# A change to a kernel

A Trainium2 kernel in raw Bass. Each change is traced through the code before it is run; then its result is given, and at the end why.

## The inputs

From the reference program:

~~~python
D_MODEL = 1024
BATCH = 1
SEQ = 512
DEPTH = 2
DEC_BATCH = 8
DEC_SEQ = 8
PAST_LEN = 2048
PAGE_SIZE = 128
N_A = DEPTH // 2
N_B = DEPTH - N_A
CONV_WIDTH = 31
D_FF = 4 * D_MODEL
PLE_DIM = 256
N_HEADS = 8
QK_NOPE = 128
QK_ROPE = 64
V_HEAD = 128
KV_LORA = 512
Q_LORA = 768
ROPE_THETA = 10000.0
Q_BLOCK = 128
EPS = 1e-6
SM_SCALE = (QK_NOPE + QK_ROPE) ** -0.5
kernel_name = 'yoco_conformer_mla_decoder_step'
_drawn_inputs = setup_inputs
def setup_inputs(seed: int = 0) -> dict:
    key = jax.random.key(seed)
    ks = iter(jax.random.split(key, 48))
    def nrm(shape, scale):
        return jax.random.normal(next(ks), shape, jnp.float32) * scale
    def gain(shape):
        return 1.0 + nrm(shape, 0.05)
    n_pages = PAST_LEN // PAGE_SIZE
    n_used = DEC_BATCH * n_pages
    n_phys = n_used + n_used // 4
    page_table = jax.random.permutation(next(ks), n_phys)[:n_used].reshape(DEC_BATCH, n_pages).astype(jnp.int32)
    return {
        'x_prompt': nrm((BATCH, SEQ, D_MODEL), 1.0),
        'x_sample': nrm((DEC_BATCH, DEC_SEQ, D_MODEL), 1.0),
        'state_conv': nrm((N_A, DEC_BATCH, CONV_WIDTH - 1, D_MODEL), 1.0),
        'cache_kv_latent': nrm((n_phys, PAGE_SIZE, KV_LORA), 1.0),
        'cache_k_rope': nrm((n_phys, PAGE_SIZE, QK_ROPE), 1.0),
        'page_table': page_table,
        'p_prompt': nrm((DEPTH, BATCH, SEQ, PLE_DIM), 1.0),
        'p_sample': nrm((DEPTH, DEC_BATCH, DEC_SEQ, PLE_DIM), 1.0),
        'norm_mix_pre': gain((DEPTH, D_MODEL)),
        'norm_mix_post': gain((DEPTH, D_MODEL)),
        'norm_ff_pre': gain((DEPTH, D_MODEL)),
        'norm_ff_post': gain((DEPTH, D_MODEL)),
        'conv_pw1': nrm((N_A, D_MODEL, 2 * D_MODEL), D_MODEL ** -0.5),
        'conv_dw': nrm((N_A, CONV_WIDTH, D_MODEL), CONV_WIDTH ** -0.5),
        'conv_dw_bias': nrm((N_A, D_MODEL), 0.01),
        'conv_ln_g': gain((N_A, D_MODEL)),
        'conv_ln_b': nrm((N_A, D_MODEL), 0.01),
        'conv_pw2': nrm((N_A, D_MODEL, D_MODEL), D_MODEL ** -0.5),
        'kv_in_norm': gain((D_MODEL,)),
        'w_dkv': nrm((D_MODEL, KV_LORA + QK_ROPE), D_MODEL ** -0.5),
        'kv_norm': gain((KV_LORA,)),
        'w_uk': nrm((KV_LORA, N_HEADS, QK_NOPE), KV_LORA ** -0.5),
        'w_uv': nrm((KV_LORA, N_HEADS, V_HEAD), KV_LORA ** -0.5),
        'w_dq': nrm((N_B, D_MODEL, Q_LORA), D_MODEL ** -0.5),
        'q_norm': gain((N_B, Q_LORA)),
        'w_uq': nrm((N_B, Q_LORA, N_HEADS * (QK_NOPE + QK_ROPE)), Q_LORA ** -0.5),
        'w_o': nrm((N_B, N_HEADS * V_HEAD, D_MODEL), (N_HEADS * V_HEAD) ** -0.5),
        'w_up': nrm((DEPTH, D_MODEL, D_FF), D_MODEL ** -0.5),
        'w_down': nrm((DEPTH, D_FF, D_MODEL), D_FF ** -0.5),
        'ple_proj': nrm((DEPTH, PLE_DIM, D_MODEL), PLE_DIM ** -0.5),
        'ple_gate': nrm((DEPTH, D_MODEL, D_MODEL), D_MODEL ** -0.5),
    }
def setup_inputs(seed=0):
    import zlib
    import numpy as np
    out = dict(_drawn_inputs(seed))
    spreads = {}
    factors = {'conv_dw_bias': 2.947, 'conv_ln_b': 6.042}
    for name, (base, spread) in spreads.items():
        noise = np.random.default_rng([zlib.crc32(name.encode()), seed]).standard_normal(out[name].shape)
        drawn = base * np.exp(spread * noise) if base else spread * noise
        out[name] = __import__('jax').numpy.asarray(drawn.astype(out[name].dtype))
    for name, factor in factors.items():
        out[name] = (out[name] * factor).astype(out[name].dtype)
    return out
~~~

## The kernel

This version passes the check below. Parts that the changes do not touch are left out, as marked.

~~~python
from contextlib import ExitStack
import numpy as np
import concourse.bass as bass
from concourse import mybir
F32 = mybir.dt.float32
F32R = mybir.dt.float32r
I32 = mybir.dt.int32
ACT = mybir.ActivationFunctionType
ALU = mybir.AluOpType
AX = mybir.AxisListType
P = 128
D = 1024
# ... lines 13 to 16 left out
NS, TQ = 8, 8
# ... lines 18 to 28 left out
NCH = FF // P // FC
PLE = 256
NH, DN, DR, DV = 8, 128, 64, 128
CL, QL = 512, 768
PAGES, PAGE = 16, 128
# ... lines 34 to 44 left out
        self.at = {k: n + 1 for n, k in enumerate(keys)}
# ... lines 46 to 52 left out
RAW0, DENSE0, UNIT0, UNITS = {}, {}, {}, {}
# ... lines 54 to 80 left out
DENSE = [(g, k, j) for g, (k, j) in enumerate(KIND) if k not in ("cache", "uv")]
PART0, PART_AT = [], []
# ... lines 83 to 95 left out
TILES = {p: [(h, j, t) for g in groups for h in range(2) for j in g for t in range(slab_tiles(p, j))]
# ... lines 97 to 101 left out
def used_by():
    last = {}
    for p, tiles in TILES.items():
        for n, (_, j, t) in enumerate(tiles):
# ... lines 106 to 108 left out
        for at, (kind, c, n) in enumerate(FF_UNITS):
            s, q = divmod(n, 2) if kind == "U" else (n // 4, n % 4 // 2)
            last[DENSE0[p] + FF_SLABS.index((kind, c, s)), q] = UNIT0[p] + at + 1
    for c in range(NCH):
        for n in range(8):
            last[DENSE0["mlp1"] + 4 * c + n % 4 // 2, n % 2] = UNIT0["mlp1"] + 24 * c + n + 1
        for n in range(16):
            last[DENSE0["mlp1"] + 4 * c + 2 + n % 8 // 4, n % 4 // 2] = UNIT0["mlp1"] + 24 * c + 8 + n + 1
    return last
USED_BY = used_by()
LANDED = [16 * sum(PARTS[g % RING:g + 1:RING]) for g in range(len(PARTS))]
STATS = [("x0", KT), ("lv", KT), ("y0", KT), ("x1", KT), ("m0", KT), ("x2", KT), ("ck", CL // P), ("cq", QL // P),
# ... lines 121 to 154 left out
GAINS = [("mix_pre0", KT), ("mix_pre1", KT), ("mix_post0", KT), ("mix_post1", KT), ("ff_pre0", KT), ("ff_pre1", KT),
         ("ff_post0", KT), ("ff_post1", KT), ("dw_bias", KT), ("ln_g", KT), ("ln_b", KT), ("kv_in", KT),
         ("kv_norm", CL // P), ("q_norm", QL // P)]
# ... lines 158 to 166 left out
def unit_of(st, h, m):
# ... lines 168 to 174 left out
    return u0 + tiles_of(st).index((h, m))
def freed(u):
    return BANKS + u + 1
def decoder_step(nc, io):
    with ExitStack() as ctx:
        def sb(name, shape, dt=F32):
            return ctx.enter_context(nc.sbuf_tensor(name, shape, dt))
        def sem(name):
            return ctx.enter_context(nc.semaphore(name))
        PS = ctx.enter_context(nc.psum_tensor("bank", [P, 8, 512], F32))
        bank = [PS[:, i, :] for i in range(8)]
        X = sb("X", [P, KT, T])
        AH, AL = sb("AH", [P, KT, T], F32R), sb("AL", [P, KT, T], F32R)
# ... lines 188 to 191 left out
        BH, BL = sb("BH", [P, FC, T], F32R), sb("BL", [P, FC, T], F32R)
        Y = sb("Y", [P, KT, T])
        with nc.sbuf_tensor("HELD", [P, RING * SLOT + 2 * WRING * WPART], F32) as HELD:
            pass
        RAW = sb("RAW", [P, RING, SLOT])
        WH, WL = sb("WH", [P, WRING, WPART], F32R), sb("WL", [P, WRING, WPART], F32R)
        R1 = sb("R1", [P, 2, H])
        with nc.sbuf_tensor("LATENTS", [P, 4 * TP], F32) as LATENTS:
            pass
        R2 = sb("R2", [P, 2, H])
        acc, sq = sb("acc", [P, 2, H]), sb("sq", [P, 2, H])
        scaled, prod = sb("scaled", [P, 2, H]), sb("prod", [P, 2, H])
        root = sb("root", [P, 2, H])
        ident, ones = sb("ident", [P, P]), sb("ones", [P, P])
        gains = sb("gains", [P, NG])
        taps = sb("taps", [P, KT, CW])
        eps = sb("eps", [P, 1])
        tiny = sb("tiny", [P, 8])
        with nc.sbuf_tensor("MORE", [P, 5 * PLE + 4 * WPART], F32R) as MORE:
            pass
        S = sb("S", [P, 8064])
# ... lines 213 to 227 left out
        QLAT = S[:, 2880:4928].rearrange("p (s c q) -> p s c q", s=NS, c=4)
# ... lines 229 to 236 left out
        LATS = LATENTS[:, :].rearrange("p (c h s t) -> p c h s t", c=4, h=NH, s=NS)
# ... lines 238 to 249 left out
        hi_done, lo_done, pe_read_raw = sem("hi_done"), sem("lo_done"), sem("pe_read_raw")
        unit_done, bank_free = sem("unit_done"), sem("bank_free")
        consts, ones_set, vecs, x_in = sem("consts"), sem("ones_set"), sem("vecs"), sem("x_in")
# ... lines 253 to 259 left out
        SG = NS // 2 * (CW - 1)
# ... lines 261 to 267 left out
        def copied(n):
            return (y_copied_a, BY_ACT.index(n) + 1) if n in BY_ACT else (y_copied_v, n - sum(a < n for a in BY_ACT) + 1)
# ... lines 270 to 310 left out
        SLABS = {n: s for n, s, *_ in PHASES}
        KR_STEP = 7
        SM = Order([("mask",), ("new_top",)] + [(w, j) for j in range(2) for w in ("top", "bias")] + [("sum", j) for j in range(2)])
        NSM = len(SM.at)
        UNITS2 = 2 * NS
        CHUNKS = 3
        OUTS = 3
        MERGES = 5
        Q4_PARTS = 18
        UNIT_PAGES = 8 * CL
        ROPES = [HELD[:, 4 * UNIT_PAGES:4 * UNIT_PAGES + 8 * DR], HELD[:, 4 * UNIT_PAGES + 8 * DR:4 * UNIT_PAGES + 16 * DR],
                 S[:, 2304:2816], S[:, 6720:7232]]
        def half_pages(u, s):
            a = (u + 1) % 4 * UNIT_PAGES + s * 4 * CL
            return HELD[:, a:a + 4 * CL]
        def unit_ropes(u):
            return ROPES[u % 4]
        kvt_done, kvt_used, key_halves = sem("kvt_done"), sem("kvt_used"), sem("key_halves")
        v_mm, v_used, uk_mm, uk_used, ql_mm, ql_used = (sem("v_mm"), sem("v_used"), sem("uk_mm"), sem("uk_used"),
                                                        sem("ql_mm"), sem("ql_used"))
        s_mm, s_masked, s_max, s_exp, s_rec, p_ready = (sem("s_mm"), sem("s_masked"), sem("s_max"), sem("s_exp"),
# ... lines 332 to 342 stand in the diff
            sem("new_mm"), sem("csn_set"), sem("sm_step"), sem("exp_done"), sem("spt_mm"),
            sem("spt_c"), sem("out_mm"), sem("lat_out"))
        out_done = sem("out_done")
        dve_step, dup_set, zeroed = sem("dve_step"), sem("dup_set"), sem("zeroed")
# ... lines 347 to 411 stand in the diff
                return RAW[:, g % RING, a:b]
            def free(g, i=0):
                kind, j = KIND[g - RING]
                if kind == "cache":
                    sp.wait_ge(unit_read, UNITS2)
                    return
                if kind == "uv":
                    sp.wait_ge(uv_mm, 4 * j + 4)
                    return
                if kind == "kvh":
                    sp.wait_ge(pe_read_raw, j + 1)
                sp.wait_ge(lo_done, PART0[DENSE0[kind] + j + 1])
            def dense(phase, w, kt, n, first=0):
                for j in range(SLABS[phase]):
# ... lines 426 to 430 left out
            def mlp(layer, phase):
                up = io["w_up"][layer].rearrange("(k p) (c n) -> p c k n", p=P, n=256)
                down = io["w_down"][layer].rearrange("(c k p) n -> p c k n", p=P, k=FC)
                g0, d0 = RAW0[phase], DENSE0[phase]
                with sp.Fori(0, NCH) as i:
                    for j in range(RING):
                        g = g0 + j
                        dst = slot(g, 0, WSLOT)
                        sp.wait_ge(lo_done, PART0[d0 + j - RING + 1] + 2 * RING * i)
                        sp.wait_ge(ones_set, 1)
                        if j < 2:
                            sp.dma_start(dst.rearrange("p (c k n) -> p c k n", c=1, k=KT),
                                         up[:, bass.ds(2 * i + j, 1)]).then_inc(landed[g % RING], 16)
                        else:
                            n = (j - 2) * 512
                            sp.dma_start(dst.rearrange("p (c k n) -> p c k n", c=1, k=FC),
                                         down[:, bass.ds(i, 1), :, n:n + 512]).then_inc(landed[g % RING], 16)
# ... lines 448 to 501 left out
            for j in range(3):
# ... lines 503 to 508 left out
                else:
                    for c in range(2):
                        sp.dma_start(slot(g, 0, KT * P).rearrange("p (k n) -> p k n", k=KT)[:, :, 64 * c:64 * c + 64],
                                     wk[:, :, CL:CL + DR]).then_inc(landed[g % RING], 16)
# ... lines 513 to 516 left out
            for j in range(6):
# ... lines 518 to 520 left out
                heads, e0, e1 = ((2 * j, 2 * j + 1), 0, DN) if j < 4 else (range(4 * (j - 4), 4 * (j - 4) + 4), DN, DN + DR)
# ... lines 522 to 524 left out
            for j in range(4):
                g = RAW0["kvh"] + j
# ... lines 527 to 535 left out
            sp.wait_ge(unit_read, UNITS2 - 2)
            dense("wo", io["w_o"][0], KT, 256)
            sp.wait_ge(unit_read, UNITS2)
# ... lines 539 to 589 left out
        def part_width(d):
            kt, n = slab_shape(*DENSE[d][1:])
            return kt, n // (PART0[d + 1] - PART0[d])
        def raw_part(d, q):
            g, kind, j = DENSE[d]
            if kind == "kvh":
# ... lines 596 to 599 left out
        spare = PART0[DENSE0["mlp1"]]
# ... lines 601 to 612 left out
        def split_part(t, d, q):
            room = part_room(t, PART0[d] + q)
            if DENSE[d][1] == "kvh":
# ... lines 616 to 618 left out
        def prev(order, key, back):
            n = order.at[key] - back
            return next((k for k, v in order.at.items() if v == n), None)
        def used_at(d, q):
            _, kind, j = DENSE[d]
            if kind == "kvh":
                return (v_mm, j + 1) if q else (kvt_done, 2 * j + 2)
            return unit_done, USED_BY[d, q]
        @block.scalar
        def _(act):
            def hi_part(w):
# ... lines 630 to 635 left out
                if DENSE[d][1] == "wo":
                    act.wait_ge(unit_read, UNITS2 - 1)
# ... lines 638 to 701 left out
            act.wait_ge(ones_set, 3)
# ... lines 703 to 1078 left out
            def kv_output(j):
# ... lines 1080 to 1083 left out
                nc.scalar.activation(kv_stage[0:n, 0:CL], bank[4][0:n, 0:CL], ACT.Copy).then_inc(kv_staged, 1)
                nc.scalar.activation(kv_stage[0:n, CL:CL + DR], bank[5][0:n, 0:DR], ACT.Copy).then_inc(kv_staged, 1)
# ... lines 1086 to 1099 left out
            def head_keys(hd):
                act.wait_ge(kvt_done, hd + 1)
                if hd:
                    act.wait_ge(s_mm, 4 * hd)
# ... lines 1104 to 1112 left out
            def pt(hd, qb):
                n = 4 * hd + qb
                act.wait_ge(pt_mm, n + 1)
                if qb == 0 and hd:
                    act.wait_ge(pv_mm, hd)
# ... lines 1118 to 1123 left out
            def head_out(hd):
                act.wait_ge(pv_mm, hd + 1)
# ... lines 1126 to 1161 left out
            def turned_weights(u):
                act.wait_ge(spt_mm, u + 1)
                if u:
                    act.wait_ge(unit_read, u)
# ... lines 1166 to 1170 left out
            nc.scalar.activation(CSN[0:64], bank[2][0:64, 0:CL], ACT.Copy).then_inc(csn_set, 1)
# ... lines 1172 to 1188 left out
            def output(n):
                act.wait_ge(y_turned, n + 1)
                if PIECES[n][0] == 4:
                    act.wait_ge(lo_done, PART0[DENSE0["gate1"] + 1])
# ... lines 1193 to 1208 left out
        def _(pool):
            def lo_part(w):
                d, q = PART_AT[w]
                pool.wait_ge(hi_done, w + 1)
                if DENSE[d][1] == "wo":
                    pool.wait_ge(unit_read, UNITS2 - 1)
                dst, src, hi = split_part(WL, d, q), raw_part(d, q), split_part(WH, d, q).bitcast(F32)
                pieces = 4 if w in SHORTEST_PARTS else 2 if w in SHORT_PARTS else 1
                for _ in range(pieces - 1):
# ... lines 1218 to 1220 left out
                nc.gpsimd.tensor_tensor(dst, src, hi, ALU.subtract).then_inc(lo_done, 1)
            def lo(d):
                for w in range(PART0[d], PART0[d + 1]):
                    lo_part(w)
            part = [PART0[DENSE0["pw2"] + 2]]
# ... lines 1226 to 1229 left out
            def add(st, h, m):
                pool.wait_ge(sq_done, SQ(st, h, m))
                src, dst = sq[:, SQ(st, h, m) % 2, :], gathered(st, h)
                if m == 0:
                    before = [k for k in SUMS[:SUMS.index((st, h))] if k[1] == h]
# ... lines 1235 to 1240 left out
            nc.gpsimd.memset(ones[:], 1.0 / D).then_inc(ones_set, 1)
            nc.gpsimd.memset(eps[:], EPS).then_inc(ones_set, 1)
            nc.gpsimd.memset(V[:, :, 0:CW - 1], 0.0).then_inc(ones_set, 1)
# ... lines 1244 to 1247 left out
            pool.wait_ge(lo_done, 2)
            lo(1)
            def gated_rows(m, h):
                pool.wait_ge(gate_sig, 2 * m + h + 1)
                if h == 0:
                    nc.gpsimd.tensor_tensor(V[:, m, CW - 1:CW - 1 + H], scaled[:, 0, :], prod[:, 0, :], ALU.mult)\
                        .then_inc(v_done, 1)
                    return
                nc.gpsimd.tensor_tensor(V[:, m, CW - 1 + H:VP], scaled[:, 1, 0:TP - H], prod[:, 1, 0:TP - H],
                                        ALU.mult).then_inc(v_done, 1)
                nc.gpsimd.tensor_tensor(
                    V[:, m, VP:VW].rearrange("p (s c) -> p s c", s=NS)[:, :, CW - 1:VSQ],
                    scaled[:, 1, TP - H:H].rearrange("p (s c) -> p s c", s=NS),
                    prod[:, 1, TP - H:H].rearrange("p (s c) -> p s c", s=NS), ALU.mult).then_inc(v_done, 1)
# ... lines 1262 to 1264 left out
            for m in range(KT):
# ... lines 1266 to 1272 left out
                if m < KT - 1:
                    gated_rows(m + 1, 0)
                    lo_part(PART0[m + 3])
                    gated_rows(m + 1, 1)
                    lo_part(PART0[m + 3] + 1)
# ... lines 1278 to 1405 left out
            for m in range(3, 6):
                add("cq", 1, m)
            lo_next(2)
            pool.wait_ge(ck_val, 8)
            nc.gpsimd.tensor_copy(CS[:, :, :], CK[:, :, TP:T]).then_inc(cs_done, 1)
            pool.wait_ge(cs_done, 1)
            nc.gpsimd.memset(KRZ[0][DR:P], 0.0).then_inc(key_halves, 1)
            pool.wait_ge(key_halves, 1)
            rest = part[0] + 20
            lo_next(PART0[DENSE0["kvh"]] + 2 - part[0])
            pool.wait_ge(lo_done, part[0])
            pool.wait_ge(rope_step, 4)
            nc.gpsimd.tensor_copy(KRZ[0][0:DR], KR[0:DR, 0:TP]).then_inc(key_halves, 1)
            pool.wait_ge(kv_turned, 5)
# ... lines 1420 to 1425 stand in the diff
                dst = Q4[1 if i else 0]
                for d in range(4):
                    for m in range(4):
                        a = (m + d) % 4
                        nc.gpsimd.tensor_copy(dst[32 * a:32 * a + 32, 4 * m:4 * m + 4], QLAT[32 * m:32 * m + 32, i])\
                            .then_inc(q4_staged, 1)
# ... lines 1432 to 1445 stand in the diff
                nc.gpsimd.tensor_copy(QS[:, 0:4, :], QLAT[:, i]).then_inc(qs_set, 1)
                for r in range(2):
                    nc.gpsimd.tensor_copy(QS[:, 4 + r, :], QRS[r][:, 64 * i:64 * i + 64]).then_inc(qs_set, 1)
                pool.wait_ge(q4_staged, Q4_PARTS * (i + 1))
# ... lines 1450 to 1455 stand in the diff
            for _ in range(3):
                pool.sem_inc(qs_set, 1)
            lo_next(rest - part[0])
            after_mixer("y1")
            mlp(1)
        @block.vector
        def _(dve):
            steps = [0]
            def link(ins):
                steps[0] += 1
                ins.then_inc(dve_step, 1)
                dve.wait_ge(dve_step, steps[0])
            def lo(v, h, m, src):
                dve.wait_ge(a_hi, A(v, h, m))
                g = gain_of[v]
                if g:
                    nc.vector.scalar_tensor_tensor(out=half(AL, m, h), in0=src, scalar=gain(g, m),
                                                   in1=half(AH, m, h).bitcast(F32), op0=ALU.mult, op1=ALU.subtract)\
# ... lines 1474 to 1477 left out
            def row(st, h):
                dve.wait_ge(sum_done, SUM(st, h))
                f = R1[:, h, :]
                if st in ("m0", "m1"):
                    link(nc.vector.tensor_tensor(acc[:, h, :], f, f, ALU.mult))
                    f = acc[:, h, :]
                link(nc.vector.tensor_tensor(R2[:, h, :], f, f, ALU.mult))
                nc.vector.tensor_tensor(root[:, h, :], bank[4 + h][:, 0:H], R2[:, h, :], ALU.mult).then_inc(row_step, 1)
            def rstd(st, h):
                dve.wait_ge(root_done, ROOT(st, h))
                if st in SCALED_BY_INPUT:
                    link(nc.vector.reciprocal(root[:, h, :], root[:, h, :]))
                    f = acc[:, h, :] if st in ("m0", "m1") else R1[:, h, :]
                    nc.vector.tensor_tensor(rstd_row(st, h), root[:, h, :], f, ALU.mult).then_inc(rstd_done, 1)
# ... lines 1492 to 1494 left out
            def update(st, h, post, v, first=0, last=KT + 1):
                def scaled_by_rstd(m):
                    if m >= 2:
                        dve.wait_ge(x_done, XU(st, h, m - 2))
                    nc.vector.scalar_tensor_tensor(out=scaled_tile_of(st, h, m), in0=half(Y, m, h), scalar=gain(post, m),
                                                   in1=rstd_row(st, h), op0=ALU.mult, op1=ALU.mult).then_inc(y_scaled, 1)
# ... lines 1501 to 1521 left out
            def weight_lo(w):
                d, q = PART_AT[w]
                dve.wait_ge(hi_done, w + 1)
                nc.vector.tensor_tensor(split_part(WL, d, q), raw_part(d, q), split_part(WH, d, q).bitcast(F32),
                                        ALU.subtract).then_inc(lo_done, 1)
            def scaled_rows(m, h):
                for t, buf in enumerate((scaled, prod)):
# ... lines 1529 to 1532 left out
                    nc.vector.tensor_tensor(buf[:, h, :], bank[n][:, 0:H], R1[:, h, :], ALU.mult).then_inc(bank_free, 1)
            def convolve(m, first, last):
# ... lines 1535 to 1538 left out
                for c in range(first, last):
                    dst, src, w = chain[c % 2], V[:, m, c:c + H], taps[:, m, c:c + 1]
                    if c == 0:
                        nc.vector.tensor_scalar(dst, src, w, gain("dw_bias", m), ALU.mult, ALU.add).then_inc(conv_step, 1)
                    elif c == 1:
                        nc.vector.tensor_scalar(dst, src, w, None, ALU.mult).then_inc(conv_step, 1)
                    else:
                        dve.wait_ge(conv_step, c - 1 + CWV * m)
                        nc.vector.scalar_tensor_tensor(out=dst, in0=src, scalar=w, in1=dst, op0=ALU.mult, op1=ALU.add)\
# ... lines 1548 to 1562 left out
            late = [0]
            def conv_late_taps(n):
                if late[0] == 0:
                    dve.wait_ge(history_copied, KT)
                for x in range(late[0], min(late[0] + n, KT * CW)):
                    m, c = divmod(x, CW)
                    w = taps[:, m, c:c + 1]
                    for part in range(2):
                        if part == 0:
                            run, src, out = bank[6][:, 0:TP - H], V[:, m, H + c:TP + c], Y[:, m, H:TP]
                        else:
                            run = bank[6][:, TP - H:H].rearrange("p (s t) -> p s t", s=NS)
                            src = V[:, m, VP:VW].rearrange("p (s c) -> p s c", s=NS)[:, :, c:c + TQ]
                            out = Y[:, m, TP:T].rearrange("p (s t) -> p s t", s=NS)
                        if 2 * x + part >= 2:
                            dve.wait_ge(conv_late, 2 * x + part - 1)
                        if c == 0:
                            nc.vector.tensor_scalar(run, src, w, gain("dw_bias", m), ALU.mult, ALU.add)\
                                .then_inc(conv_late, 1)
                        else:
                            nc.vector.scalar_tensor_tensor(out=run if c < CW - 1 else out, in0=src, scalar=w, in1=run,
                                                           op0=ALU.mult, op1=ALU.add).then_inc(conv_late, 1)
                late[0] += n
# ... lines 1586 to 1623 left out
            def scaled_tile(h, m):
# ... lines 1625 to 1627 left out
                nc.vector.tensor_tensor(z_slot(h, m), half(Y, m, h), rstd_row("lv", h), ALU.mult)\
# ... lines 1629 to 1644 left out
            def u_square(phase, c, n):
                at = (0 if phase == "ffa" else 4 * NCH) + 4 * c + n + 1
                ring = R1 if phase == "ffa" else RS
                dve.wait_ge(relu_done, at)
                dve.wait_ge(u_lo, at)
                nc.vector.tensor_tensor(prod[:, n % 2, :], ring[:, n % 2, :],
                                        bank[(UNIT0[phase] + FF_AT["U", c, n]) % BANKS][:, 0:H], ALU.mult)\
# ... lines 1652 to 1753 left out
            def mlp(layer):
                post, v, sty, stx, st = (f"mix_post{layer}", f"ff{layer}", f"y{layer}", f"x{2 * layer + 1}", f"m{layer}")
                u0, b0 = UNIT0[f"mlp{layer}"], UP * NCH * layer
                def u_square(c, n):
                    dve.wait_ge(relu_done, b0 + n + 1 + UP * c)
                    dve.wait_ge(u_lo, b0 + n + 1 + UP * c)
                    nc.vector.tensor_tensor(prod[:, n % 2, :], R1[:, n % 2, :], bank[(u0 + n) % BANKS][:, 0:H],
                                            ALU.mult).then_inc(bank_free, 1)
# ... lines 1762 to 1775 left out
                def embed(first, last):
                    evacuate(f"ple{layer}", lambda h, m: half(E, m, h), [(h, t) for h, _, t in TILES["ple0"]], first,
# ... lines 1778 to 1825 left out
            def gate(layer, first, last):
                for n, (h, m) in list(enumerate(GATE_ORDER))[first:last]:
                    dve.wait_ge(sig_done, 16 * layer + n + 1)
                    nc.vector.tensor_tensor(R1[:, n % 2, :], prod[:, n % 2, :], half(E, m, h), ALU.mult)\
# ... lines 1830 to 1862 left out
            link(nc.vector.tensor_tensor(KR, KR, r1, ALU.mult))
# ... lines 1864 to 1871 left out
            def ck_value(h):
                dve.wait_ge(rstd_done, RSTD("ck", h))
                for m in range(4):
                    nc.vector.scalar_tensor_tensor(out=half(CK, m, h), in0=half(CK, m, h), scalar=gain("kv_norm", m),
                                                   in1=rstd_row("ck", h), op0=ALU.mult, op1=ALU.mult).then_inc(ck_val, 1)
# ... lines 1877 to 1881 left out
            def cq_value(h, m):
                if h or m > 1:
                    dve.wait_ge(a_lo, A("cq", *((h, m - 2) if m > 1 else (0, m + 4))))
                nc.vector.scalar_tensor_tensor(out=bank[6 + m % 2][:, 0:H], in0=half(Y, m, h), scalar=gain("q_norm", m),
                                               in1=rstd_row("cq", h), op0=ALU.mult, op1=ALU.mult).then_inc(cq_scaled, 1)
# ... lines 1887 to 1909 left out
            def rotate(n, t):
                dve.wait_ge(rot_done, n + 1)
                for b, c0, c1 in ((6, 0, TP), (7, TP, T)):
                    nc.vector.tensor_tensor(flat["prod"][:, c0:c1], bank[b][:, 0:c1 - c0], SIN[:, c0:c1], ALU.mult)\
                        .then_inc(rope_step, 1)
                nc.vector.tensor_tensor(t, t, COS, ALU.mult).then_inc(rope_step, 1)
# ... lines 1916 to 1934 left out
            def head_values(hd):
                dve.wait_ge(v_mm, hd // 2 + 1)
                if hd:
                    dve.wait_ge(pv_mm, hd)
# ... lines 1939 to 1942 left out
            def head_uk(hd):
# ... lines 1944 to 1946 left out
                nc.vector.tensor_copy(ukT, bank[3][:, 0:CL]).then_inc(uk_used, 1)
            def head_latent(hd):
                dve.wait_ge(ql_mm, hd + 1)
                nc.vector.tensor_copy(QLAT.rearrange("p s c (h t) -> p c s h t", h=NH)[:, :, :, hd, :],
                                      bank[3][:, 0:256].rearrange("p (c s t) -> p c s t", c=4, s=NS))\
                    .then_inc(ql_used, 1)
            def top(hd, qb):
                n, c = 4 * hd + qb, 4 * (qb % 2)
                b = bank[4 + n % 2]
                dve.wait_ge(s_mm, n + 1)
# ... lines 1957 to 1961 left out
                nc.vector.tensor_scalar(tiny[:, c + 1:c + 2], tiny[:, c:c + 1], -SCALE, None, ALU.mult)\
                    .then_inc(s_max, 1)
            def norm(hd, qb):
                n, c = 4 * hd + qb, 4 * (qb % 2)
                dve.wait_ge(s_exp, n + 1)
                nc.vector.reciprocal(tiny[:, c + 3:c + 4], tiny[:, c + 2:c + 3]).then_inc(s_rec, 1)
                dve.wait_ge(s_rec, n + 1)
                w = (qb + 1) * P
                nc.vector.tensor_scalar(PB[n % 2][:, 0:w], PB[n % 2][:, 0:w], tiny[:, c + 3:c + 4], None,
                                        ALU.mult).then_inc(p_ready, 1)
            def head_out(hd):
                dve.wait_ge(a_hi, A("o", 0, hd))
                nc.vector.tensor_tensor(AL[:, hd, 0:TP], out_bank(hd)[:, 0:TP], AH[:, hd, 0:TP].bitcast(F32), ALU.subtract)\
                    .then_inc(a_lo, 1)
            def sample_ropes():
                for r in range(2):
                    dve.wait_ge(qrs_mm, r + 1)
                    nc.vector.tensor_copy(QRS[r].rearrange("p (s h t) -> p h s t", s=NS, h=NH),
# ... lines 1980 to 1985 stand in the diff
                    dup = DUP[e].rearrange("p (r a c) -> p a r c", r=2, a=4)
                    for a in range(4):
                        nc.vector.tensor_copy(dup[:, a], ident[:, DR * e:DR * e + DR].rearrange("p (r c) -> p r c", r=2))\
                            .then_inc(dup_set, 1)
                nc.vector.memset(KZ, 0.0).then_inc(zeroed, 1)
                nc.vector.memset(NMASK, NEG).then_inc(zeroed, 1)
                dve.wait_ge(zeroed, 2)
                for r in range(2):
                    rows = slice(32 * r, 32 * r + 32)
                    nc.vector.tensor_copy(KZ[rows, r, :], KR[rows, TP:T]).then_inc(dup_set, 1)
                nc.vector.tensor_copy(NMASK[:, 56:64], nmask).then_inc(dup_set, 1)
            def turn_pages(u, s):
                dve.wait_ge(*half_landed(u, s))
                if u >= 2:
                    dve.wait_ge(score_mm, u - 1)
                nc.vector.transpose(TURN[u % 2][:, 0:16, 128 * s:128 * s + 128].rearrange("p b (k j) -> p k b j", k=4),
                                    half_pages(u, s).rearrange("p (k b j) -> p k b j", k=4, b=16)).then_inc(keys_turned, 1)
            def turn_ropes(u):
                dve.wait_ge(*ropes_landed(u))
                nc.vector.transpose(TURN[u % 2][:, 16:18, 0:256].rearrange("p b (k j) -> p k b j", k=8),
                                    unit_ropes(u).rearrange("p (k b j) -> p k b j", k=8, b=2)).then_inc(keys_turned, 1)
# ... lines 2007 to 2018 left out
            def unit_top(u):
                i, j = divmod(u, 2)
                dve.wait_ge(score_mm, u + 1)
                step(nc.vector.tensor_reduce(col(TOP, j), all_scores(u), AX.XY, ALU.max))
                dve.wait_ge(sm_step, SM("top", j) + NSM * i)
                if j == 0:
                    step(nc.vector.tensor_scalar(nm(0), col(TOP, 0), col(TOP, 4), -SCALE, ALU.max, ALU.mult))
                else:
                    step(nc.vector.tensor_scalar(nm(j), col(TOP, j), -SCALE, nm(j - 1), ALU.mult, ALU.min))
            def unit_sum(u):
                i, j = divmod(u, 2)
# ... lines 2030 to 2032 left out
                else:
                    dve.wait_ge(sm_step, SM("sum", 0) + NSM * i)
                    step(nc.vector.tensor_scalar(total_of(j), total_of(j - 1), col(ALPHA, j), col(PSUMS, j),
                                                 ALU.mult, ALU.add))
            def gain_output(u):
                i, j = divmod(u, 2)
                dve.wait_ge(unit_read, u + 1)
                if j == 0:
                    nc.vector.tensor_copy(OUT, value_bank(u)[:, :]).then_inc(out_done, 1)
                else:
                    dve.wait_ge(out_done, 1 + OUTS * (i + 1))
                    nc.vector.scalar_tensor_tensor(out=OUT, in0=OUT, scalar=col(ALPHA, j), in1=value_bank(u)[:, :],
                                                   op0=ALU.mult, op1=ALU.add).then_inc(out_done, 1)
            def finish(i):
# ... lines 2047 to 2055 left out
                step(nc.vector.tensor_scalar(col(MERGE, 1), col(BOTH, 3), col(FACTOR, 1), None, ALU.mult))
                dve.wait_ge(merge_step, 3 + MERGES * i)
                step(nc.vector.tensor_scalar(col(MERGE, 2), col(BOTH, 1), col(FACTOR, 0), col(MERGE, 1),
                                             ALU.mult, ALU.add))
# ... lines 2060 to 2062 left out
                nc.vector.tensor_scalar(JOIN, TWICE, col(FACTOR, 0), col(MERGE, 3), ALU.mult, ALU.mult)\
# ... lines 2064 to 2080 left out
            dve.wait_ge(kvt_done, NH)
# ... lines 2082 to 2112 left out
            for i in range(NS):
                u, more = 2 * i, i < NS - 1
# ... lines 2115 to 2133 left out
            keep(NS - 1)
# ... lines 2135 to 2152 left out
        def _(pe):
# ... lines 2154 to 2158 left out
            def wpart(d, k, t):
                w = part_width(d)[1]
                q, c = divmod(t * P, w)
                a = k * w + c
                return tuple(part_room(t, PART0[d] + q)[:, a:a + P] for t in (WH, WL))
            def rows(src, k, h):
                return half(src[0], k, h), half(src[1], k, h)
            def ready(d, t, i=None):
                w = PART0[d] + t * P // part_width(d)[1] + 1
                pe.wait_ge(lo_done, w if i is None else w + 2 * RING * i)
            Asrc, Bsrc = (AH, AL), (BH, BL)
            def total(st, h):
                pe.wait_ge(acc_done, ACC(st, h, NT[st] - 1))
                before = [("lv", 1)] if (st, h) == ("x1", 0) else [k for k in SUMS[:SUMS.index((st, h))] if k[1] == h]
# ... lines 2173 to 2184 left out
            def product(phase, v, first=0, last=None, src=None):
                kt = part_width(DENSE0[phase])[0]
                for n, (h, j, t) in list(enumerate(TILES[phase]))[first:last]:
                    u, d = UNIT0[phase] + n, DENSE0[phase] + j
# ... lines 2189 to 2191 left out
                    for k in range(kt):
                        if v and n == [x[0] for x in TILES[phase]].index(h):
# ... lines 2194 to 2213 left out
            def product_by_rows(phase, v, units):
                h = TILES[phase][0][0]
                for k in range(KT):
                    pe.wait_ge(a_lo, A(v, h, k))
                    for n in range(units):
                        _, j, t = TILES[phase][n]
# ... lines 2220 to 2243 left out
            def pw1_units(m, h, first=0, last=2):
                for t in range(first, last):
                    pe.wait_ge(lo_done, 2 * m + t + 1)
# ... lines 2247 to 2280 left out
            pe.wait_ge(ones_set, 3)
# ... lines 2282 to 2534 left out
            def head_keys(hd):
                d, w, _ = head_slab(hd)
                pe.wait_ge(lo_done, PART0[d] + 1)
# ... lines 2538 to 2543 left out
                ins.then_inc(kvt_done, 1)
            def pair_values(hd, q):
                d, w, _ = head_slab(hd)
                w = (w + 1) % WRING
                pe.wait_ge(lo_done, PART0[d] + 2)
# ... lines 2549 to 2556 left out
                if q == 1:
                    ins.then_inc(v_mm, 1)
# ... lines 2559 to 2566 left out
            def head_latent(hd):
                pe.wait_ge(uk_used, hd + 1)
                if hd % 2:
                    pe.sem_inc(pe_read_raw, 1)
# ... lines 2571 to 2574 left out
            def head_scores(hd, qb):
# ... lines 2576 to 2586 left out
                nc.tensor.matmul(dst, QR[:, hd // 2, q], KRZ[hd % 2][:, 0:w], start=False, stop=True)\
                    .then_inc(s_mm, 1)
# ... lines 2589 to 2597 left out
            def head_out(hd):
# ... lines 2599 to 2605 left out
                ins.then_inc(pv_mm, 1)
# ... lines 2607 to 2620 left out
            def scores(j):
# ... lines 2622 to 2628 left out
                ins.then_inc(score_mm, 1)
# ... lines 2630 to 2635 left out
            def values(u):
# ... lines 2637 to 2645 left out
                ins.then_inc(unit_read, 1)
# ... lines 2647 to 2656 left out
            def sequence(i, e):
                pe.wait_ge(q4_set, i + 1)
                pe.wait_ge(out_done, OUTS * i + 1)
                pe.wait_ge(lat_out, i + 1)
                pe.wait_ge(keys_turned, 2 * CHUNKS * i + CHUNKS)
# ... lines 2662 to 2666 left out
                pe.wait_ge(keys_turned, 2 * CHUNKS * i + 2 * CHUNKS)
# ... lines 2668 to 2678 left out
                pe.wait_ge(qs_set, 3 * i + 3)
                new_keys([QS[:, c, :] for c in range(6)])
                pe.wait_ge(spt_c, 3 * i + 3)
                pe.sem_inc(seen, 1)
# ... lines 2683 to 2736 left out
            pe.wait_ge(swap_read, NS)
            product("wo", None, 0, 1)
            pe.wait_ge(out_done, OUTS * (NS + 1))
            pe.wait_ge(lat_out, NS + 1)
            give()
            product("wo", None, 1, 2)
            pe.wait_ge(lat_out, NS + 2)
# ... lines 2744 to 2811 left out
def kernel(**inputs):
# ... lines 2813 to 2815 left out
    arrays, io = {}, {}
# ... lines 2817 to 2819 left out
        io[name] = nc.dram_tensor(f"in_{name}", a.shape, mybir.dt.from_np(a.dtype), kind="ExternalInput").ap()
    arrays["in_consts"] = shape_constants()
    io["consts"] = nc.dram_tensor("in_consts", (P, 1600), F32, kind="ExternalInput").ap()
    for name, shape in _OUTS:
        io[name] = nc.dram_tensor(f"out_{name}", shape, F32, kind="ExternalOutput").ap()
# ... lines 2825 to 2827 left out
~~~

## The check

Each version is built for the chip and then run in the instruction-level simulator with its race detector on. The run must end, and the outputs must be finite and agree with the reference within bounds. A version can fail by a data race, a semaphore race, a deadlock, NaN or inf, wrong values, a read of memory that it has not written, or a refusal by the build. The simulator fills memory that was never written with NaN and refuses most reads of bytes that still belong to an earlier tile.

## Change 1, to the kernel above

~~~diff
--- before.py
+++ after.py
@@ -332,11 +332,11 @@
                                                         sem("s_rec"), sem("p_ready"))
         pt_mm, pt_used, pv_mm = sem("pt_mm"), sem("pt_used"), sem("pv_mm")
         table_in, keys_turned, score_mm, unit_read, q4_staged, csn_mm = (
-            [sem(f"table_in{e}") for e in range(2)], sem("keys_turned"), sem("score_mm"), sem("unit_read"), sem("q4_staged"),
+            sem("table_in"), sem("keys_turned"), sem("score_mm"), sem("unit_read"), sem("q4_staged"),
             sem("csn_mm"))
         ropes_in = [sem(f"ropes_in{k}") for k in range(4)]
         pages_in = [[sem(f"pages_in{k}{h}") for h in range(2)] for k in range(4)]
-        q4_set, qs_set, seen = sem("q4_set"), sem("qs_set"), sem("seen")
+        q4_set, qs_set, seen, rows_set, rows_read = sem("q4_set"), sem("qs_set"), sem("seen"), sem("rows_set"), sem("rows_read")
         swap_mm, swap_read, merge_step, merge_exp, fixed = (sem("swap_mm"), sem("swap_read"), sem("merge_step"),
                                                             sem("merge_exp"), sem("fixed"))
         new_mm, csn_set, sm_step, exp_done, spt_mm, spt_c, out_mm, lat_out = (
@@ -347,65 +347,16 @@
         uv_natural, uv_turned = sem("uv_natural"), sem("uv_turned")
         qrs_mm, qrs_c, uv_mm, y_turned, y_copied_v, y_copied_a = (sem("qrs_mm"), sem("qrs_c"), sem("uv_mm"),
                                                                   sem("y_turned"), sem("y_copied_v"), sem("y_copied_a"))
-        table = sb("table", [1, 2 * PAGES], I32)
+        table, rows_of, row_in_page = (sb(n, [P, NS], I32) for n in ("table", "rows_of", "row_in_page"))
         block = ctx.enter_context(nc.Block())
         def half_landed(u, s):
-            return pages_in[u % 4][s], 64 * (u // 4 + 1)
+            return pages_in[u % 4][s], 16 * (u // 4 + 1)
         def ropes_landed(u):
-            return ropes_in[u % 4], 128 * (u // 4 + 1)
+            return ropes_in[u % 4], 16 * (u // 4 + 1)
         def cache_loads(sp):
-            def load_table(i):
-                sp.dma_start(table[0:1, i % 2 * PAGES:(i % 2 + 1) * PAGES], io["page_table"][i:i + 1, :])                    .then_inc(table_in[i % 2], 16)
-            def pages_of(u):
-                i = u // 2
-                if u % 2 == 0:
-                    sp.wait_ge(table_in[i % 2], 16 * (i // 2 + 1))
-                    sp.wait_ge(ones_set, 1)
-                at = u % 4 * 8
-                pages = [sp.value_load(table[0:1, at + n:at + n + 1], min_val=0,
-                                       max_val=io["cache_kv_latent"].shape[0] - 1) for n in range(8)]
-                if u % 2 and i + 2 < NS:
-                    load_table(i + 2)
-                return pages
-            def load_latents(u, pages):
-                for n in range(8):
-                    dst = half_pages(u, n // 4).rearrange("p (a c) -> p a c", a=1)[:, :, n % 4 * CL:(n % 4 + 1) * CL]
-                    sp.dma_start(dst, io["cache_kv_latent"].rearrange("n p c -> p n c")[:, bass.ds(pages[n], 1)])\
-                        .then_inc(half_landed(u, n // 4)[0], 16)
-            def load_ropes(u, pages):
-                for n in range(8):
-                    dst = unit_ropes(u).rearrange("p (a c) -> p a c", a=1)[:, :, n * DR:(n + 1) * DR]
-                    sp.dma_start(dst, io["cache_k_rope"].rearrange("n p c -> p n c")[:, bass.ds(pages[n], 1)])\
-                        .then_inc(ropes_landed(u)[0], 16)
-            load_table(0)
-            load_table(1)
-            sp.wait_ge(ones_set, 1)
-            sp.wait_ge(lo_done, PART0[DENSE0["kvh"] + 4])
-            sp.wait_ge(pe_read_raw, 3)
-            pages = pages_of(0)
-            load_latents(0, pages)
-            sp.wait_ge(kvt_done, NH)
-            sp.wait_ge(v_mm, NH // 2)
-            load_ropes(0, pages)
-            pages = pages_of(1)
-            load_latents(1, pages)
-            load_ropes(1, pages)
-            pages = pages_of(2)
-            load_latents(2, pages)
-            late = pages_of(3)
-            sp.wait_ge(ones_set, 1)
-            sp.wait_ge(pe_read_raw, 4)
-            load_latents(3, late)
-            sp.wait_ge(s_mm, 4 * NH)
-            load_ropes(2, pages)
-            sp.wait_ge(pv_mm, NH)
-            load_ropes(3, late)
-            for u in range(4, UNITS2):
-                pages = pages_of(u)
-                sp.wait_ge(ones_set, 1)
-                sp.wait_ge(unit_read, u - 3)
-                load_latents(u, pages)
-                load_ropes(u, pages)
+            for n in range(PAGES):
+                sp.dma_start(table[8 * n:8 * n + 8, :], io["page_table"].rearrange("s (n o) -> n o s", o=1)[n]
+                             .broadcast_to((8, NS)), allow_slow_non_contiguous=True).then_inc(table_in, 16)
         @block.sync
         def _(sp):
             def slot(g, a, b):
@@ -1420,6 +1371,7 @@
             pool.wait_ge(key_halves, 2)
             nc.gpsimd.memset(KRZ[1][0:DR], 0.0).then_inc(key_halves, 1)
             pool.wait_ge(key_halves, 3)
+            nc.gpsimd.iota(row_in_page[:, :], [[0, NS]], base=0, channel_multiplier=1).then_inc(rows_set, 1)
             before = PART0[DENSE0["wo"]]
             lo_next(before - part[0])
             def stage_queries(i):
@@ -1432,14 +1384,48 @@
                     pool.wait_ge(q4_staged, Q4_PARTS * i + 4 * d + 4)
                 for r in range(2):
                     nc.gpsimd.tensor_copy(dst[:, 16 + r], QRS[r][:, 64 * i:64 * i + 64]).then_inc(q4_staged, 1)
+            early = [(0, "latents"), (0, "ropes"), (1, "latents"), (1, "ropes"), (2, "latents"), (3, "latents"), (2, "ropes"),
+                     (3, "ropes")]
+            order = early + [(u, w) for u in range(4, UNITS2) for w in ("latents", "ropes")]
+            def ROWS_READ(u, w):
+                return sum(2 if k == "latents" else 1 for _, k in order[:order.index((u, w)) + 1])
+            def load_latents(u):
+                i, j = divmod(u, 2)
+                for s in range(2):
+                    nc.gpsimd.indirect_dma_start(
+                        half_pages(u, s), None, io["cache_kv_latent"].rearrange("n (g k) c -> (n g) (k c)", g=8),
+                        bass.IndirectOffsetOnAxis(ap=rows_of[:, i:i + 1], axis=0),
+                        element_offset=(8 * j + 4 * s) * CL, engine_sem=rows_read).then_inc(half_landed(u, s)[0], 16)
+                pool.wait_ge(rows_read, ROWS_READ(u, "latents"))
+            def load_ropes(u):
+                i, j = divmod(u, 2)
+                nc.gpsimd.indirect_dma_start(
+                    unit_ropes(u), None, io["cache_k_rope"].rearrange("n (g k) c -> (n g) (k c)", g=8),
+                    bass.IndirectOffsetOnAxis(ap=rows_of[:, i:i + 1], axis=0),
+                    element_offset=8 * j * DR, engine_sem=rows_read).then_inc(ropes_landed(u)[0], 16)
+                pool.wait_ge(rows_read, ROWS_READ(u, "ropes"))
+            pool.wait_ge(rows_set, 3)
+            pool.wait_ge(lo_done, PART0[DENSE0["kvh"] + 4])
+            pool.wait_ge(pe_read_raw, 3)
+            load_latents(0)
+            pool.wait_ge(kvt_done, NH)
+            pool.wait_ge(v_mm, NH // 2)
+            load_ropes(0)
+            load_latents(1)
+            load_ropes(1)
+            load_latents(2)
+            pool.wait_ge(pe_read_raw, 4)
+            load_latents(3)
             pool.wait_ge(ql_used, NH)
             pool.wait_ge(qrs_c, 2)
             stage_queries(0)
             pool.wait_ge(q4_staged, Q4_PARTS)
             pool.sem_inc(q4_set, 1)
             pool.wait_ge(s_mm, 4 * NH)
+            load_ropes(2)
             stage_queries(1)
             pool.wait_ge(pv_mm, NH)
+            load_ropes(3)
             for i in range(1, NS):
                 if i > 1:
                     pool.wait_ge(new_mm, i)
@@ -1450,6 +1436,10 @@
                 pool.wait_ge(score_mm, 2 * i)
                 nc.gpsimd.tensor_copy(Q4[0], Q4[1]).then_inc(q4_set, 1)
                 if i < NS - 1:
+                    for u in (2 * i + 2, 2 * i + 3):
+                        pool.wait_ge(unit_read, u - 3)
+                        load_latents(u)
+                        load_ropes(u)
                     pool.wait_ge(q4_set, i + 1)
                     stage_queries(i + 1)
             pool.wait_ge(new_mm, NS)
@@ -1980,6 +1970,12 @@
                                           bank[r][:, 0:512].rearrange("p (h s t) -> p h s t", s=NS, h=NH))\
                         .then_inc(qrs_c, 1)
             def set_constants():
+                dve.wait_ge(rows_set, 1)
+                nc.vector.tensor_scalar(row_in_page[:, :], row_in_page[:, :], 7, None, ALU.bitwise_and).then_inc(rows_set, 1)
+                dve.wait_ge(table_in, 16 * PAGES)
+                dve.wait_ge(rows_set, 2)
+                nc.vector.scalar_tensor_tensor(out=rows_of[:, :], in0=table[:, :], scalar=8.0, in1=row_in_page[:, :],
+                                               op0=ALU.mult, op1=ALU.add).then_inc(rows_set, 1)
                 dve.wait_ge(kv_turned, 5)
                 dve.wait_ge(cs_done, 1)
                 for e in range(2):
~~~

### Trace

1. The diff, hunk by hunk.
- Hunk 1: `table_in` becomes one semaphore; `rows_set` and `rows_read` are new.
- Hunk 2: `table`, `rows_of`, `row_in_page` become [128, 8] int32. `half_landed` and `ropes_landed` count 16 per round instead of 64 and 128. `cache_loads` shrinks to 16 broadcast DMAs into `table`; the sync engine's page loads and their waits go.
- Hunk 3: a Pool `iota` into `row_in_page`, `rows_set` +1.
- Hunk 4: Pool indirect DMAs into `half_pages` (HELD) and `unit_ropes` (HELD, S), with `rows_read`, for units 0 to 3.
- Hunk 5: the loads of units 4 to 13 and on, inside the loop over `i`.
- Hunk 6: the Vector engine computes `rows_of` in `set_constants`.

2. `table`. DMA n writes partitions 8n to 8n+7 with `page_table[:, n]` along the free axis; n = 0 covers 0 to 7, n = 15 covers 120 to 127. All 128 partitions are written once. Sixteen DMAs share `table_in`, and the only wait is `16 * PAGES` = 256. Can different increments meet it? Only the full total reaches 256, so no.

3. `rows_set`. Pool's iota makes 1; the `bitwise_and` waits 1 and makes 2; the `scalar_tensor_tensor` waits 2 and 256 and makes 3; `pool.wait_ge(rows_set, 3)` precedes the first gather. Each increment waits for the one before it. Partition p holds `page_table[s, p // 8] * 8 + p % 8`, at most 159·8 + 7 = 1279, inside the 1280 rows of the view and exact in fp32. All operands are in SBUF from partition 0. The Trainium skill ("GPSIMD Engine Reference") gives `iota` and indirect DMA to this engine. On an int32 `bitwise_and` with the immediate 7 as the builder lowers it, the Trainium skill does not say; that stays a small risk.

4. What a gather fetches. A view row `(n g)` holds 16 tokens of 512 values. With `element_offset=(8 * j + 4 * s) * CL`, partition p reads tokens k = 8j+4s to 8j+4s+3 of group p % 8 of page p // 8. For (j, s) = (0,0), (0,1), (1,0), (1,1) k runs 0–3, 4–7, 8–11, 12–15: each cached token once. The ropes take k = 8j to 8j+7, so block k of the ropes matches block k of the latents on each partition. Cached tokens are only permuted, alike for both tensors. The last read ends at 12·512 + 2048 = 8192, the row's end. One DMA per half gives 16 per round, which matches the new counts.

5. `rows_read`. `load_latents(0)` issues two DMAs and waits 2; `load_ropes(0)` waits 3; then 5, 6, 8, 10, 11, 12, in the order of `early`, which is the order of the calls. Unit 4 waits 14 and 15; unit 15 ends at 12 + 12·3 = 48. Every wait is for the total issued so far, so none is ambiguous.

6. Loop coverage and deadlock. i = 1 loads units 4, 5; i = 6 loads 14, 15; i = 7 loads none. At i = 1 Pool waits `score_mm` 2, increments `q4_set` to 2, then waits `unit_read` 1 and 2, the values of units 0 and 1. PE needs `qs_set` 3 for sequence 0, and Pool issues those copies earlier in the same trip. `sequence(1)` needs `q4_set` 2, issued before the waits, and units 2, 3, loaded early. The placing of `values` in PE lies in lines left out. In the prologue, `pe_read_raw` 4 comes from `head_latent(7)`, which precedes `ql_used` 8, already waited on there. `lo_next(before - part[0])` issues the remaining kvh parts before Pool blocks on the new waits. The place of the call to `set_constants` is left out; it already waited `kv_turned` 5, which Pool passes just before the iota. No cycle shows in the printed lines.

7. Reuse of slots. Unit u overwrites the slot of unit u−4. `pool.wait_ge(unit_read, u - 3)` means units 0 to u−4 are read by PE; for u = 4 that is unit 0, for u = 15 unit 11. This is the wait the sync engine had. The waits for units 0 to 3 (`lo_done`, `pe_read_raw` 3 and 4, `kvt_done`, `v_mm`, `s_mm` 32, `pv_mm` 8) all stand before the same loads as before.

8. The waits that were not carried over. The removed block held `sp.wait_ge(ones_set, 1)` four times; these are met from the start and order no cache data. But the removed block also ran on the sync engine, and later lines of that engine remain: `sp.wait_ge(unit_read, UNITS2 - 2)` then `dense("wo", ...)`. Does anything the sync engine issues next rely on waits it no longer passes? `unit_read` 14 follows, through PE, the landing of units up to 13 and everything before. The slabs of `wo` go into RAW, which HELD overlies. Unit 14 sits in HELD slot 3, unit 15 in slot 0, each 4096 floats. Slots 1 and 2 (units 12, 13) are free at 14, and `free` waits `unit_read` 16 for kind "cache". These waits also cover the Pool loads, since a unit is read only after it has landed. What the sync engine issues between `cache_loads` and line 536, and the "uv" loads, are in lines left out.

9. Writes into HELD by another issuer. Unit 0 goes to HELD slot 1, over RAW bytes that sync DMAs wrote and ACT, Pool and PE read. Pool's `lo_done` wait covers its own reads, each of which waited `hi_done`, so ACT's reads and the landing too. `pe_read_raw` 3 covers PE up to pair 2, and slot 0 waits for 4. The rope slots in S and the tail of HELD follow `kvt_done`, `v_mm`, `s_mm`, `pv_mm`. Each is closed by the wait named.

10. Semaphore reuse on `pages_in` and `ropes_in`. The Trainium skill ("DMA: Bandwidth & Descriptors") warns that two DMAs in flight on one semaphore can fill each other's count. Unit 4 increments `ropes_in[0]` to 32 only after `unit_read` 1. PE's scores of unit 0 waited `keys_turned`, which follows `dve.wait_ge(*ropes_landed(0))`, so the second DMA is behind the wait for 16. The same chain holds for `pages_in`.

11. Neighbours and space. The iota touches only `row_in_page`. The Q4 copy stays in flight beside the gathers, on other bytes, and is waited by `q4_set`. `table` held 128 bytes per partition; the three new tensors hold 96. Each gather has 128 rows, few descriptors.

12. Weighing. No race, ambiguous wait, cycle or wrong index follows from the printed lines. The remaining risks, in order: a builder refusal of the int32 operations or of the gather's form, then a cycle through the unseen place of `set_constants`. The riskiest new access is the gather into a reused HELD slot, closed by `pool.wait_ge(unit_read, u - 3)`. The forecast is a pass.

Verdict before the run: it passes the check (chance of passing: 66 in 100).

### Result

The version failed with a data race.

~~~text
RaceCondition: Serialization hazard (Pool instruction with Q7 core 2 reading SBUF partitions 32-47 then Pool instruction with Q7 core 0 reading SBUF partitions 32-47): the earlier instruction completes at semaphore $210 >= 16 and engine Pool has only waited for $210 >= 0 when the current instruction issues; two Q7 cores both reading, or both writing, the same 16 SBUF partitions at the same time can corrupt data and hang the Pool engine (seen on trn2 hardware). Make the Pool engine wait for the earlier instruction's completion before it issues the current one.
Earlier instruction:
I-4676 :  PL DMACopy out=[dt.float32@HELD_set+6144:[[17408, 128], [1, 2048]]] in=[dt.float32@in_cache_kv_latent_set:[[8192, 1280], [1, 8192]], dt.int32@rows_of_set:[[8, 128], [1, 1]], R[Pool_last_index_4674]] queue=qPoolDynamic mode=Copy oob_is_err=True cce_op=AluOpType.bypass single_packet=False ant_dge_precooked=False  update:S[pages_in01]+=16 update:S[rows_read]++1
Current instruction:
I-4713 :  PL TensorCopy out=[dt.float32@S_set+258304:[[8064, 32], [1, 256]]] in=[dt.float32@S_set+260928:[[8064, 32], [1, 256]]]  update:S[q4_staged]++1
~~~

## Trying a fix

The earlier line is the gather into `HELD_set+6144`, `half_pages(0, 1)`: Q7 core 2 reads partitions 32-47 of `rows_of`. The current line is the m = 1, d = 0 copy of `stage_queries(0)`; 260928 = 32 · 8064 + 2880, so `QLAT[32 * m:32 * m + 32, i]` starts at partition 32 and core 0 reads 32-47. `rows_read` is waited, but the 16 belongs to `pages_in01`, the gather's completion, on which Pool has 0. The change moved these loads onto Pool and set this off. A repair can supply every gather's landing before the next quadrant copies. `ropes_in` and the loop's loads have the same gap, and `load_ropes(3)` lands unwaited before `stage_queries(2)`. Draining a list at the top of `stage_queries` covers all and keeps the gathers overlapping.

~~~diff
--- before.py
+++ after.py
@@ -1375,5 +1375,8 @@
             before = PART0[DENSE0["wo"]]
             lo_next(before - part[0])
+            in_flight = []
             def stage_queries(i):
+                while in_flight:
+                    pool.wait_ge(*in_flight.pop(0))
                 dst = Q4[1 if i else 0]
                 for d in range(4):
@@ -1397,4 +1400,5 @@
                         bass.IndirectOffsetOnAxis(ap=rows_of[:, i:i + 1], axis=0),
                         element_offset=(8 * j + 4 * s) * CL, engine_sem=rows_read).then_inc(half_landed(u, s)[0], 16)
+                    in_flight.append(half_landed(u, s))
                 pool.wait_ge(rows_read, ROWS_READ(u, "latents"))
             def load_ropes(u):
@@ -1404,4 +1408,5 @@
                     bass.IndirectOffsetOnAxis(ap=rows_of[:, i:i + 1], axis=0),
                     element_offset=8 * j * DR, engine_sem=rows_read).then_inc(ropes_landed(u)[0], 16)
+                in_flight.append(ropes_landed(u))
                 pool.wait_ge(rows_read, ROWS_READ(u, "ropes"))
             pool.wait_ge(rows_set, 3)
~~~

Each gather issued is waited at its full count before the next copies that start at partition 32, 64 or 96. Each semaphore is drained before its slot's next gather, so the counts 16 to 64 stay unambiguous, and a landing needs no other engine, so no cycle arises. The opposite order is covered by the `q4_staged` waits. The main risk is a second fault hidden behind this one, in the sync engine's left-out loads or later slot reuse. Chance of passing: 72 in 100.

The patched version passed the check.

The pass confirms that landing waits before `stage_queries` are enough under this check; the patched version was not run on a chip. The patch cures the reported fault by real waits. It gives up the overlap of the quadrant copies with gathers in flight, and it may order more than the index read needs. The `rows_read` waits were kept.

## Why change 1 failed

The rule comes from the message: two Q7 cores may not both read, or both write, the same 16 partitions at once, whatever the bytes. Before the change the loads ran on the sync engine, and `q4_staged` waits separated the copy groups.

The Trainium skill ("GPSIMD Engine Reference") says consecutive Pool instructions are no barrier between cores. Whether `rows_read` already marks the end of the index read was not run.

The trace in hindsight. Step 5 counted `rows_read` correctly (2, 3, 5, 6, 8, 10, 11, 12, ending at 48) and closed with "so none is ambiguous". It never asked what that increment signals, or whether Pool itself waits for a gather to land.

Step 11 was the place for the fault. It cleared neighbours by bytes, "in flight beside the gathers, on other bytes", and never visited `stage_queries`, which follows the gathers on Pool. Step 3 cited the GPSIMD page without its warning on consecutive Pool instructions.

The printed code showed both halves. No printed Pool wait in the failing version names `half_landed` or `ropes_landed`. In `stage_queries`, the copies of 32 partitions give partitions 32-47 to core 0, while a gather with 128 index rows gives them to core 2. The wait `pool.wait_ge(q4_staged, Q4_PARTS * i + 4 * d + 4)` at d = 3 was a hint: it stands between those copies and the copies into `dst[:, 16 + r]`, which write other bytes but give the same partitions to other cores.

Step 12's claim that no race follows from the printed lines was false, and the gather into a reused HELD slot, which it called the riskiest new access, was not the one that failed. The risks ranked in step 12, a refusal and a cycle, did not appear, and the patched version passed with no second fault.

To carry over. When indirect DMAs with SBUF indices move onto the Pool engine, list the Pool instructions before and after them whose operands start at another partition, so that a different core reads, or writes, the same 16 partitions, and compare partitions, not bytes. Check that Pool has waited for the completion of the earlier instruction of each such pair before it issues the later one. For a gather that is the full count of its round on its own completion semaphore; this checker did not accept an `engine_sem` wait.
